# A change to a kernel

A Trainium2 kernel in Tile for eight cores. Each change is traced through the code before it is run; then its result is given, and at the end why.

## The inputs

From the reference program:

~~~python
D_MODEL = 2048
BATCH = 1
SEQ = 256
DEPTH = 1
CTX_LEN = 256
GRID_W = 64
MIX_WIDTH = D_MODEL
HYENA_WIDTH = MIX_WIDTH // 2
HYENA_GROUPS = 8
HYENA_PROJ = 3 * HYENA_WIDTH
FILTER_BANDS = 16
FILTER_EMB = 1 + 2 * FILTER_BANDS
FILTER_HIDDEN = 64
FILTER_TARGET = 1e-2
FILTER_FAST_PCT = 0.3
FILTER_SLOW_PCT = 1.5
GLA_HEADS = 8
GLA_DV = (MIX_WIDTH - HYENA_WIDTH) // GLA_HEADS
GLA_DK = GLA_DV // 2
GLA_QK = GLA_HEADS * GLA_DK
GLA_V = GLA_HEADS * GLA_DV
GLA_RANK = 16
GLA_GATE_TAU = 16.0
GLA_CHUNK = 64
GLA_STATE_COLS = GLA_QK + GLA_V + 2 * GLA_RANK
GLA_PROJ = GLA_STATE_COLS + GLA_QK + GLA_V
IN_WIDTH = HYENA_PROJ + GLA_PROJ
D_FF = 5632
NORM_EPS = 1e-6
kernel_name = 'hybrid_hyena_gla_dit_block'
~~~

The reference program's inputs, by name, type and shape, before any split over the cores:

~~~text
x: bfloat16 [1, 256, 2048]
c: bfloat16 [1, 2048]
ctx: bfloat16 [1, 256, 2048]
c_ctx: bfloat16 [2048]
w_mod: bfloat16 [1, 2048, 12288]
b_mod: bfloat16 [1, 12288]
g_attn: bfloat16 [1, 2048]
w_in: bfloat16 [1, 2048, 6176]
hy_conv: bfloat16 [1, 3, 3072]
hy_w1: bfloat16 [1, 33, 64]
hy_b1: bfloat16 [1, 64]
hy_freq: bfloat16 [1, 64]
hy_w2: bfloat16 [1, 64, 64]
hy_b2: bfloat16 [1, 64]
hy_w3: bfloat16 [1, 64, 2048]
hy_bias: bfloat16 [1, 1024]
hy_out_g: bfloat16 [1, 1024]
gla_wg_f: bfloat16 [1, 16, 512]
gla_bg_f: bfloat16 [1, 512]
gla_wg_b: bfloat16 [1, 16, 512]
gla_bg_b: bfloat16 [1, 512]
gla_out_g: bfloat16 [1, 128]
w_out: bfloat16 [1, 2048, 2048]
g_ffn: bfloat16 [1, 2048]
ffn_w_up: bfloat16 [1, 2048, 11264]
ffn_conv: bfloat16 [1, 3, 3, 5632]
ffn_w_down: bfloat16 [1, 5632, 2048]
g_final: bfloat16 [2048]
~~~

## The kernel

This version passes the check below. Parts that the changes do not touch are left out, as marked.

~~~python
import numpy as np
import ml_dtypes
import concourse.bass as bass
from concourse import mybir
from concourse.replica_groups import get_hbm_peer
BF = mybir.dt.bfloat16
F32 = mybir.dt.float32
U8 = mybir.dt.uint8
ACT = mybir.ActivationFunctionType
ALU = mybir.AluOpType
CORES = ("core_a", "core_b", "hbm")
SLICES = ("hbm", "core_a", "core_b")
GROUPS = [list(range(8))]
EPS = 1e-6
SIGMA = [4 * (r % 2) + r // 2 for r in range(8)]
PE_CONV = (2, 4, 5)
def input_shard_spec():
    last = lambda n, ax: (None,) * (n - 1) + (ax,)
    return {
        "x": last(3, "hbm"),
        "ctx": last(3, "hbm"),
        "w_in": (None, "hbm", None),
        "g_attn": last(2, SLICES),
        "g_ffn": last(2, SLICES),
        "g_final": last(1, SLICES),
        "w_out": last(3, SLICES),
        "hy_bias": last(2, CORES),
        "hy_out_g": last(2, CORES),
        "gla_wg_f": last(3, CORES),
        "gla_bg_f": last(2, CORES),
        "gla_wg_b": last(3, CORES),
        "gla_bg_b": last(2, CORES),
        "ffn_conv": last(4, CORES),
        "ffn_w_down": (None, CORES, None),
    }
def _constants():
# ... lines 37 to 44 left out
    def tiles(a):
        return a.reshape(2, 128, 256).transpose(1, 0, 2).reshape(128, 512)
    dft = np.concatenate([tiles(np.cos(ang)), tiles(np.sin(ang)), tiles(np.cos(ang).T), tiles(np.sin(ang).T)], axis=1).astype(bf)
    mask = (n[:, None] <= n[None, :]).astype(np.uint8)
    mask = np.concatenate([mask, mask], axis=1)
    pos = np.arange(256, dtype=np.float64)
    t = pos / 255
# ... lines 52 to 69 left out
def kernel(tc, ins, outs):
# ... lines 71 to 79 left out
    V, S, G, P, SP = nc.vector, nc.scalar, nc.gpsimd, nc.tensor, nc.sync
    pid_s, pid_g, pid_v, pid_a = SP.partition_id(), G.partition_id(), V.partition_id(), S.partition_id()
# ... lines 82 to 87 left out
    with tc.sbuf_pool(name="sb", bufs=1) as sb, tc.psum_pool(name="ps", bufs=4) as pp, tc.manual_schedule():
        BUFS = {"s16": 3, "s8": 7, "s4": 6, "t2": 5, "t1": 8, "tu": 6}
        def st(shape, dt=BF, name=None, tag=None):
            if tag is None:
                return sb.tile(shape, dt, name=name)
            return sb.tile(shape, dt, name=name, tag=tag, bufs=BUFS[tag])
        def bank(dt=F32, name="bank"):
            return pp.tile([128, 512 if dt == F32 else 1024], dt, name=name, tag="bank", bufs=4)
        def big(name):
            return pp.tile([128, 2, 512], F32, name=name, tag="big", bufs=2)
        def after(later, first):
            tc.add_manual_dep(later.ins, first.ins.name, mybir.DependencyInfo(mybir.DependencyClass.Sync, mybir.DependencyReason.DATA))
        queue = []
        def load(dst, src, depth=4, gate=None):
            d = SP.dma_start(out=dst, in_=src)
            if gate is not None:
                after(d, gate)
            if len(queue) >= depth:
                after(d, queue[-depth])
            queue.append(d)
            return d
        def flat(ap, p="p a b -> p (a b)"):
            return ap.rearrange(p)
        S.preload_act_table_set("silu_and_others")
        crow = st([32, 128], name="crow")
        S.dma_start(out=crow[0:16, :], in_=ins["c"].rearrange("a (k p) -> (a k) p", p=128))
        S.dma_start(out=crow[16:32, :], in_=ins["c_ctx"].rearrange("(k p) -> k p", p=128))
        csm = st([128, 256], name="csm")
        S.dma_start(out=csm[:], in_=c_small[:, :])
# ... lines 117 to 121 left out
        for dst, src in ((cin, cr), (xin, xr)):
# ... lines 123 to 125 left out
        wmod = ins["w_mod"].rearrange("a (k p) (s n) -> p (a k) s n", p=128, s=6)
        def load_mod(dst, sec, k0, k1, depth=4, gate=None):
            return load(dst, wmod[:, k0:k1, sec, bass.ds(slice_s, 256)], depth, gate)
        for s in (0, 1):
            load_mod(wm1[:, 0:8, s, :], s, 0, 8)
        cf = st([128, 129], F32, name="cf")
        G.dma_start(out=cf[:], in_=c_f32[:, :])
        identf, epst = cf[:, 0:128], cf[:, 128:129]
        bmod = st([1, 6, 256], name="bmod")
        G.dma_start(out=bmod[:], in_=ins["b_mod"].rearrange("a (s n) -> a s n", s=6)[:, :, bass.ds(slice_g, 256)])
        rowa = st([4, 128], name="rowa")
        G.dma_start(out=rowa[0:2, :], in_=ins["g_attn"].rearrange("a (j p) -> (a j) p", p=128))
        G.dma_start(out=rowa[2:4, :], in_=ins["g_ffn"].rearrange("a (j p) -> (a j) p", p=128))
        onesr = st([1, 128], name="onesr")
        V.memset(onesr[:], 1.0)
        onesf = st([8, 128], F32, name="onesf")
# ... lines 142 to 163 left out
        sqv = st([128, 1024], name="sqv", tag="t2")
        def square(col, src, eng):
            if eng is S:
                return S.activation(sqj[:], src, ACT.Square, accum_out=ssq[:, col:col + 1])
            return V.scalar_tensor_tensor(sqv[:], src, 1.0, src, ALU.mult, ALU.mult, accum_out=ssq[:, col:col + 1])
# ... lines 169 to 181 left out
        with tc.collective(replica_groups=GROUPS, shared_outs=[modall[:], ssall[:]], sems=2) as cc:
# ... lines 183 to 207 left out
            pm = bank(name="pm")
            def gemv(k0, k1):
                for k in range(k0, k1):
                    for b in range(4):
                        P.matmul(pm[:, 2 * b:2 * b + 2], lhsT=wm1[:, k, b // 2, (b % 2) * 128:(b % 2 + 1) * 128], rhs=sc[:, k:k + 17:16], start=(k == 0 and b == 0), stop=False, skip_group_check=True)
# ... lines 213 to 217 left out
            S.activation(rst[:], rst[:], ACT.Exp, scale=-0.5)
            def normalise(key, src, t, eng):
                pb = bank(BF)
                for k in range(8):
                    P.transpose(pb[:, k * 128:(k + 1) * 128], src[:, t, k * 128:(k + 1) * 128], ident)
                dst = xT[key][:, :, t * 128:(t + 1) * 128]
                if eng is S:
                    S.activation(dst, pb[:].rearrange("p (k n) -> p k n", k=8), ACT.Copy)
                else:
                    V.tensor_copy(dst, pb[:].rearrange("p (k n) -> p k n", k=8))
# ... lines 228 to 234 left out
            MAGIC = 12582912.0
            def sine(dst, src, bias):
                u = st([64, 256], F32, name="su", tag="t1")
                r = st([64, 256], F32, name="sr", tag="t1")
                V.tensor_scalar(u[:], src, bias, frq[:], ALU.add, ALU.mult)
                V.tensor_scalar(r[:], u[:], MAGIC, None, ALU.add)
                V.tensor_scalar(r[:], r[:], MAGIC, None, ALU.subtract)
                V.tensor_tensor(u[:], u[:], r[:], ALU.subtract)
                S.activation(dst, u[:], ACT.Sin, scale=6.283185)
# ... lines 244 to 267 left out
        wH = st([128, 3, 8, 256], name="wH", tag="s16")
        def load_in(dst, col, step, width, gate=None, split=1):
            n = 8 // split
            for k in range(0, 8, n):
                src = win[:, k:k + n, bass.ds(q_s * step + col, width)] if step else win[:, k:k + n, col:col + width]
                load(dst[:, k:k + n, :], src, gate=gate)
# ... lines 274 to 299 left out
        G.dma_start(out=pcore[:], in_=c_pcore[bass.ds(pid_g, 1), :, :].rearrange("a p n -> p (a n)"))
        G.dma_start(out=wg[0:16, 0:64], in_=ins["gla_wg_f"].rearrange("a k n -> (a k) n"))
        G.dma_start(out=wg[16:32, 64:128], in_=ins["gla_wg_b"].rearrange("a k n -> (a k) n"))
        G.dma_start(out=wg[32:33, 0:64], in_=ins["gla_bg_f"][:, :])
        G.dma_start(out=wg[32:33, 64:128], in_=ins["gla_bg_b"][:, :])
        hyb = st([1, 128], name="hyb")
        G.dma_start(out=hyb[:], in_=ins["hy_bias"][:, :])
        mask = st([128, 2, 128], U8, name="mask")
        G.dma_start(out=mask[:], in_=c_mask[:, :].rearrange("p (c n) -> p c n", c=2))
        crw = st([9, 704], name="crw")
        G.dma_start(out=crw[:], in_=ins["ffn_conv"].rearrange("a h w n -> (a h w) n"))
        dec = pcore[:, 0:512].rearrange("p (t n) -> p t n", t=2)
        qsel, ksel = pcore[:, 512:640], pcore[:, 640:768]
        def modulate(key, o):
            for k in range(8):
                q, j = k // 2, k % 2
                V.tensor_scalar(xT[key][:, k, :], xT[key][:, k, :], msel[:, q, 4 * j + o:4 * j + o + 1], msel[:, q, 4 * j + 2 + o:4 * j + 3 + o], ALU.mult, ALU.add)
# ... lines 317 to 319 left out
        for _ in range(3):
# ... lines 321 to 341 left out
        recG = st([128, 256], name="recG")
# ... lines 343 to 345 left out
        hall = [st([128, 8, 258], name="hall%d" % j, tag="s4") for j in range(2)]
        x1T = st([128, 2, 256], F32, name="x1T")
        ssa = st([8, 256], F32, name="ssa")
        ssm = st([1, 256], F32, name="ssm")
        mixer_outs = [recA, recB, recQ, recG] + recH + yall + hall + [ssa]
        with tc.collective(replica_groups=GROUPS, shared_outs=[a[:] for a in mixer_outs], sems=12) as cc:
            def swap(dst, src, sem):
                for arm in tc.SwitchCoreId([mybir.EngineType.Pool]):
                    pr = get_hbm_peer(arm.pa)
                    cc.remote_dma(dst, src, remote_sem=cc.sems[sem], pid=pr.peer_pid, routing_id=pr.peer_routing_id, dma_engine_mask=pr.peer_dma_mask)
                cc.wait_inc(cc.sems[sem], 16, acquire=[dst])
            def gather(dst, src, sem):
                inc = cc.remote_dma_broadcast_einops(dst, src, remote_sem=cc.sems[sem], repeat="R p f -> S p R f")
                cc.wait_inc(cc.sems[sem], inc, acquire=[dst])
            mem = lambda ap, i: ap.rearrange("p t (m n) -> p t m n", m=2)[:, :, bass.ds(i, 1), :].rearrange("p t m n -> p t (m n)")
            def pair_features(w):
                ph = bank()
                for m in range(2):
                    for k in range(8):
                        P.matmul(ph[:, m * 256:(m + 1) * 256], lhsT=w[:, k, m * 128:(m + 1) * 128], rhs=xx[:, k, :], start=(k == 0), stop=(k == 7))
                return ph
            def part(ph, i):
                return ph[:].rearrange("p (m n) -> p m n", m=2)[:, bass.ds(i, 1), :].rearrange("p m n -> p (m n)")
# ... lines 369 to 372 left out
            def features_half(ph, w, m):
                for k in range(8):
                    P.matmul(ph[:, m * 256:(m + 1) * 256], lhsT=w[:, k, m * 128:(m + 1) * 128], rhs=xx[:, k, :], start=(k == 0), stop=(k == 7))
            def hyena_evac(s, ph):
                S.activation(payH[:, s, :], part(ph, peer_a), ACT.Copy)
                swap(recH[s][:], payH[:, s, :], 4 + s)
                S.activation(ownH[:, s, :], part(ph, own_a), ACT.Copy)
            def hyena_conv(s):
                pv = bank()
                V.tensor_tensor(ownH[:, s, :], ownH[:, s, :], recH[s][:], ALU.add)
                for n, (tp, o, i) in enumerate(((1, slice(0, 256), slice(0, 256)), (0, slice(1, 256), slice(0, 255)), (2, slice(0, 255), slice(1, 256)))):
                    P.matmul(pv[:, o], lhsT=dgH[:, 3 * tp + s, :], rhs=ownH[:, s, i], start=(n == 0), stop=(n == 2), skip_group_check=True)
                return pv
# ... lines 386 to 444 left out
            A = st([128, 512], F32, name="A", tag="t2")
# ... lines 446 to 475 left out
            pv1 = hyena_conv(1)
            cv1 = st([128, 256], F32, name="cv1", tag="tu")
            S.activation(cv1[:], pv1[:, 0:256], ACT.Copy)
            zc = st([128, 256], name="zc")
            V.tensor_tensor(zc[:], pv2[:, 0:256], cv1[:], ALU.mult)
# ... lines 481 to 485 left out
            ka = st([128, 2, 128], name="ka")
            kb = st([128, 2, 2, 128], name="kb")
            pkv = pk[:].rearrange("p (r f c) -> p r f c", r=2, f=2)
            S.activation(ka[:], pkv[:, 0, :, :], ACT.Copy, scale=1.0 / 256)
            for i in range(2):
                S.activation(kb[:, :, i, :], pkv[:, 1, :, :], ACT.Copy, scale=(1.0 if i == 0 else -1.0) / 256)
            p_g = bank()
            features_half(p_g, wQ[:, :, 128:384], 0)
            S.activation(wc[:], A[:, 256:512], ACT.Exp, scale=sgn[:, 1:2], bias=rf[:, 0:1])
            pz = bank(BF)
            for t in range(2):
                P.transpose(pz[:, t * 128:(t + 1) * 128], zc[:, t * 128:(t + 1) * 128], ident)
            zT = st([128, 2, 128], name="zT")
            V.tensor_copy(zT[:], pz[:, 0:256].rearrange("p (t c) -> p t c", t=2))
            V.tensor_tensor(recQ[:], payQ[:], recQ[:], ALU.add)
            features_half(p_g, wQ[:, :, 128:384], 1)
            S.activation(payG[:], part(p_g, peer_a), ACT.Copy)
            swap(recG[:], payG[:], 3)
            S.activation(gs[:], part(p_g, own_a), ACT.Copy)
            pZ = bank()
            for f in range(2):
                for ri in range(2):
                    o = (f * 2 + ri) * 128
                    for t in range(2):
                        P.matmul(pZ[:, o:o + 128], lhsT=dft[:, ri, t, f * 128:(f + 1) * 128], rhs=zT[:, t, :], start=(t == 0), stop=(t == 1))
            pq2 = bank()
            P.matmul(pq2[:, 256:512], lhsT=ksel, rhs=recQ[:, 256:512], start=True, stop=True)
            P.matmul(pq2[:, 0:256], lhsT=qsel, rhs=recQ[:, 0:256], start=True, stop=True)
            qe = st([128, 256], name="qe")
            ke = st([128, 256], name="ke")
            V.tensor_tensor(ke[:], pq2[:, 256:512], ek[:], ALU.mult)
            V.tensor_tensor(qe[:], pq2[:, 0:256], eq[:], ALU.mult)
            S.activation(ec[:], ec[:], ACT.Exp)
            pm2 = big("pm2")
            def gemv2(i):
                s = (2, 4, 3)[i]
                for k in range(16):
                    for j in range(2):
                        P.matmul(pm2[:, 0, 2 * i + j:2 * i + j + 1], lhsT=wm2[s][:, k, j * 128:(j + 1) * 128], rhs=sc[:, k:k + 1], start=(i == 0 and k == 0 and j == 0), stop=False, skip_group_check=True)
                for j in range(2):
                    P.matmul(pm2[:, 0, 2 * i + j:2 * i + j + 1], lhsT=bmod[:, s, j * 128:(j + 1) * 128], rhs=onesr[:, 0:1], start=False, stop=(i == 2 and j == 1), skip_group_check=True)
            pv0 = hyena_conv(0)
            cv0 = st([128, 256], F32, name="cv0", tag="tu")
            S.activation(cv0[:], pv0[:, 0:256], ACT.Copy)
            gemv2(0)
            psf = big("pscore")
            for c in range(2):
                lo, hi = slice(c * 128, c * 128 + 64), slice(c * 128 + 64, (c + 1) * 128)
                al = slice(c * 128, (c + 1) * 128)
                F, B = slice(0, 64), slice(64, 128)
                P.matmul(psf[:, 0, hi], lhsT=ke[F, al], rhs=qe[F, hi], start=True, stop=True)
                P.matmul(psf[F, 0, lo], lhsT=ke[F, lo], rhs=qe[F, lo], start=True, stop=True)
                P.matmul(psf[B, 0, lo], lhsT=zb[F, :], rhs=qe[F, lo], start=True, stop=True)
                P.matmul(psf[:, 1, lo], lhsT=ke[B, al], rhs=qe[B, lo], start=True, stop=True)
                P.matmul(psf[B, 1, hi], lhsT=ke[B, hi], rhs=qe[B, hi], start=True, stop=True)
                P.matmul(psf[F, 1, hi], lhsT=zb[B, :], rhs=qe[B, hi], start=True, stop=True)
            sco = st([128, 2, 128], name="sco")
            S.activation(sco[:], psf[:, 1, 0:256].rearrange("p (c n) -> p c n", c=2), ACT.Copy)
            pw = bank(BF)
            for t in range(2):
                P.transpose(pw[:, t * 128:(t + 1) * 128], wc[:, t * 128:(t + 1) * 128], ident)
            for c in range(2):
                P.transpose(pw[:, 256 + c * 128:256 + (c + 1) * 128], ke[:, c * 128:(c + 1) * 128], ident)
            ya = st([128, 2, 2, 128], name="ya", tag="t1")
            yb = st([128, 2, 2, 128], name="yb", tag="t1")
            pZv = pZ[:].rearrange("p (f r c) -> p f r c", f=2, r=2)
            V.tensor_tensor(ya[:], pZv, ka[:].unsqueeze(2).to_broadcast([128, 2, 2, 128]), ALU.mult)
            for r in range(2):
                V.tensor_tensor(yb[:, :, r, :], pZv[:, :, 1 - r, :], kb[:, :, r, :], ALU.mult)
            eg = st([128, 256], F32, name="eg", tag="t1")
            G.tensor_tensor(gs[:], gs[:], recG[:], ALU.add)
            kw = st([128, 2, 2, 64], name="kw")
            V.tensor_tensor(kw[:], pw[:, 0:256].rearrange("p (t d c) -> p t d c", t=2, d=2), ckv[:, :, 0:64].unsqueeze(2).to_broadcast([128, 2, 2, 64]), ALU.mult)
            V.copy_predicated(sco[:], mask[:], psf[:, 0, 0:256].rearrange("p (c n) -> p c n", c=2))
            S.activation(eg[:], gs[:], ACT.Abs)
            keT = st([128, 2, 64], name="keT")
            for c in range(2):
                S.activation(keT[:, c, :], pw[:, 256 + c * 192:256 + c * 192 + 64], ACT.Copy)
            S.activation(eg[:], eg[:], ACT.Exp, scale=-1.0)
            py = bank()
            n = 0
            for y in (ya, yb):
                for f in range(2):
                    for r in range(2):
                        P.matmul(py[:, 0:256], lhsT=y[:, f, r, :], rhs=dft[:, 2 + r, f, :], start=(n == 0), stop=(n == 7))
                        n += 1
            pus = big("pstate")
            for t in range(2):
                P.matmul(pus[:, 0, 0:128], lhsT=kw[:, t, :, :].rearrange("p d c -> p (d c)"), rhs=ckv[:, t, 64:192], start=(t == 0), stop=(t == 1))
            for c in range(2):
                P.matmul(pus[c * 64:(c + 1) * 64, 1, 0:128], lhsT=keT[:, c, :], rhs=xv[:, c, :], start=True, stop=True)
            Tt = st([128, 2, 128], name="Tt")
            for c in range(2):
                S.activation(Tt[:, c, :], pus[:, 0, 0:128], ACT.Copy, scale=ec[:, c:c + 1])
            ut2 = st([128, 128], F32, name="ut2", tag="t1")
            V.tensor_scalar(ut2[:], pus[:, 1, 0:128], ec[:, 2:3], ec[:, 3:4], ALU.mult, ALU.mult)
            V.tensor_tensor(Tt[0:64, 1, :], ut2[0:64, :], Tt[0:64, 1, :], ALU.add)
            V.tensor_tensor(Tt[64:128, 0, :], ut2[64:128, :], Tt[64:128, 0, :], ALU.add)
            S.activation(eg[:], eg[:], ACT.Ln, bias=1.0)
            def group_sq(src, nm):
                sq = st([128, 256], name="sq" + nm, tag="t1")
                S.activation(sq[:], src, ACT.Square)
                pn = bank()
                P.matmul(pn[:, 0:256], lhsT=ones, rhs=sq[:], start=True, stop=True)
                return pn
            def group_rstd(pn, nm):
                r = st([128, 256], F32, name="r" + nm, tag="t1")
                S.activation(r[:], pn[:, 0:256], ACT.Ln, bias=epst)
                S.activation(r[:], r[:], ACT.Exp, scale=-0.5)
                return r
            hy = st([128, 256], F32, name="hy", tag="t1")
            V.tensor_tensor(hy[:], py[:, 0:256], cv0[:], ALU.mult)
            pnh = group_sq(hy[:], "h")
            gemv2(1)
            V.scalar_tensor_tensor(eg[:], gs[:], 0.0, eg[:], ALU.min, ALU.subtract)
            S.activation(eg[:], eg[:], ACT.Exp)
            V.tensor_tensor(gs[:], gs[:], eg[:], ALU.mult)
            po = bank()
            for c in range(2):
                sl = slice(c * 128, (c + 1) * 128)
                P.matmul(po[:, sl], lhsT=xv[:, c, :], rhs=sco[:, c, :], start=True, stop=False)
                P.matmul(po[:, sl], lhsT=Tt[:, c, :], rhs=qe[:, sl], start=False, stop=True)
            pno = group_sq(po[:, 0:256], "o")
            rh = group_rstd(pnh, "h")
            V.scalar_tensor_tensor(ymine[:, 0, :], hy[:], prm2[:, 9:10], rh[:], ALU.mult, ALU.mult)
            gather(yall[0][:], ymine[:, 0, :], 7)
            ro = group_rstd(pno, "o")
            V.scalar_tensor_tensor(gs[:], po[:, 0:256], prm2[:, 10:11], gs[:], ALU.mult, ALU.mult)
            V.tensor_tensor(ymine[:, 1, :], gs[:], ro[:], ALU.mult)
            gather(yall[1][:], ymine[:, 1, :], 8)
            gemv2(2)
            mod2 = st([128, 3, 2], F32, name="mod2")
            V.tensor_copy(mod2[:], pm2[:, 0, 0:6].rearrange("p (s j) -> p s j", s=3))
            V.scalar_tensor_tensor(mod2[:, 1, :], mod2[:, 1, :], 1.0, prm[:, 2:4], ALU.add, ALU.mult)
            pxt = bank(BF)
            for j in range(2):
                for t in range(2):
                    P.transpose(pxt[:, j * 256 + t * 128:j * 256 + (t + 1) * 128], xsl[:, t, j * 128:(j + 1) * 128], ident)
            xsT = st([128, 2, 256], name="xsT")
            S.activation(xsT[:], pxt[:, 0:512].rearrange("p (j n) -> p j n", j=2), ACT.Copy)
            pcw = bank(BF)
            for i in range(6):
                m = 128 if i < 5 else 64
                P.transpose(pcw[0:m, i * 10:i * 10 + 9], crw[:, i * 128:i * 128 + m], ident[0:9, 0:9])
            cw = st([128, 6, 9], F32, name="cw")
            V.tensor_copy(cw[:, 0:5, :], pcw[:, 0:50].rearrange("p (i t) -> p i t", t=10)[:, :, 0:9])
            V.tensor_copy(cw[0:64, 5, :], pcw[0:64, 50:59])
            pwarm2 = big("pwarm2")
            for _ in range(9):
                P.matmul(pwarm2[:, 0, :], lhsT=zer[:, 0:128], rhs=zer[:], start=True, stop=True)
            gfin = st([128, 256], name="gfin")
            load(gfin[:], ins["g_final"].rearrange("(a n) -> a n", a=1).to_broadcast([128, 256]))
            wup = ins["ffn_w_up"].rearrange("a (k p) (s n) -> p (a k) s n", p=128, s=2)
            wUA = st([128, 16, 2, 256], name="wUA", tag="s16")
            for s in range(2):
                for k in range(0, 16, 4):
                    load(wUA[:, k:k + 4, s, :], wup[:, k:k + 4, s, bass.ds(pid_s * 704, 256)])
            wUB = []
            for h in range(2):
                w = st([128, 8, 2, 448], name="wUB%d" % h, tag="s16")
                for s in range(2):
                    for k in range(0, 8, 2):
                        load(w[:, k:k + 2, s, :], wup[:, 8 * h + k:8 * h + k + 2, s, bass.ds(pid_s * 704 + 256, 448)])
                wUB.append(w)
            pO = [bank(), bank()]
            for half, w0 in ((0, 0), (1, 8)):
                for j in range(2):
                    for R in range(8):
                        P.matmul(pO[j][:, 0:256], lhsT=wO[:, w0 + R, j * 128:(j + 1) * 128], rhs=yall[half][:, R, :], start=(half == 0 and R == 0), stop=(half == 1 and R == 7))
            V.tensor_copy(hm[:, :, 256], mod2[:, 2, :])
            incs = []
            sq1 = st([128, 2, 256], name="sq1", tag="t1")
            pss = bank()
            for j in range(2):
                V.scalar_tensor_tensor(x1T[:, j, :], pO[j][:, 0:256], mod2[:, 0, j:j + 1], xsT[:, j, :], ALU.mult, ALU.add)
                V.tensor_scalar(hm[:, j, 0:256], x1T[:, j, :], mod2[:, 1, j:j + 1], None, ALU.mult)
                incs.append(cc.remote_dma_broadcast_einops(hall[j][:], hm[:, j, :], remote_sem=cc.sems[9 + j], repeat="R p f -> S p R f"))
                S.activation(sq1[:, j, :], x1T[:, j, :], ACT.Square)
                P.matmul(pss[0:1, 0:256], lhsT=ones[:, 0:1], rhs=sq1[:, j, :], start=(j == 0), stop=(j == 1))
            for _ in range(10):
                P.matmul(pwarm2[:, 0, :], lhsT=zer[:, 0:128], rhs=zer[:], start=True, stop=True)
            V.tensor_scalar(ssm[:], pss[0:1, 0:256], 128.0, None, ALU.mult)
            incs.append(cc.remote_dma_broadcast_einops(ssa[:], ssm[:], remote_sem=cc.sems[11], repeat="R p f -> S (R p) f"))
            for i, dst in enumerate((hall[0], hall[1], ssa)):
                cc.wait_inc(cc.sems[9 + i], incs[i], acquire=[dst[:]])
        wdn = ins["ffn_w_down"].rearrange("a r n -> (a r) n")
        wD = [st([128, 2, 2048], name="wD%d" % i, tag="s8") for i in range(3)]
        wGf = st([128, 16, 256], name="wGf", tag="s8")
        dg = st([128, 27, 128], name="dg", tag="s8")
        for n_, i in enumerate(PE_CONV):
            m = 128 if i < 5 else 64
            for t in range(9):
                G.tensor_scalar(dg[0:m, n_ * 9 + t, 0:m], ident[0:m, 0:m], cw[0:m, i, t:t + 1], None, ALU.mult)
        prs = bank()
        P.matmul(prs[:, 0:256], lhsT=onesf[:], rhs=ssa[:], start=True, stop=True)
        r2 = st([128, 256], F32, name="r2")
        S.activation(r2[:], prs[:, 0:256], ACT.Ln, bias=epst)
        last_r2 = S.activation(r2[:], r2[:], ACT.Exp, scale=-0.5)
        for i in range(6):
            m = 128 if i < 5 else 64
            load(wD[i // 2][0:m, i % 2, :], wdn[i * 128:i * 128 + m, :], gate=last_r2 if i == 0 else None)
        for k in range(0, 16, 8):
            load_mod(wGf[:, k:k + 8, :], 5, k, k + 8)
        x1k = st([128, 2, 256], F32, name="x1k", tag="t2")
        px = bank()
        for t in range(2):
            for j in range(2):
                P.transpose(px[:, t * 256 + j * 128:t * 256 + (j + 1) * 128], x1T[:, j, t * 128:(t + 1) * 128], identf)
        S.activation(x1k[:], px[:].rearrange("p (t n) -> p t n", t=2), ACT.Copy)
        S.preload_act_table_set("silu_and_others")
        hid = []
        def up(i, sec, dst, m):
            n = 0
            for j in range(2):
                for R in range(8):
                    k = 2 * SIGMA[R] + j
                    if i < 2:
                        lhsT = wUA[:, k, sec, i * 128:(i + 1) * 128]
                    else:
                        lhsT = wUB[k // 8][:, k % 8, sec, (i - 2) * 128:(i - 2) * 128 + m]
                    P.matmul(dst, lhsT=lhsT, rhs=hall[j][:, R, 0:257], start=(n == 0), stop=(n == 15))
                    n += 1
        def up_tile(i):
            m = 128 if i < 5 else 64
            pa = bank()
            up(i, 0, pa[0:m, 0:257], m)
            pu = bank()
            up(i, 1, pu[0:m, 0:257], m)
            return pa, pu
        def evacuate(i, pa, pu):
            m = 128 if i < 5 else 64
            ab = sb.tile([128, 2], F32, name="ab", tag="ab", bufs=3)
            S.activation(ab[0:m, 0:1], pa[0:m, 256:257], ACT.Copy)
            S.activation(ab[0:m, 1:2], pu[0:m, 256:257], ACT.Copy)
            at = st([128, 256], F32, name="at", tag="tu")
            an = sb.tile([128, 4, 64], BF, name="an", tag="an", bufs=2)
            V.tensor_tensor(at[0:m, :], pa[0:m, 0:256], r2[0:m, :], ALU.mult)
            S.activation(an[0:m].rearrange("p r c -> p (r c)"), at[0:m, :], ACT.Identity, bias=ab[0:m, 0:1])
            ut = st([128, 256], F32, name="ut", tag="tu")
            V.tensor_tensor(ut[0:m, :], pu[0:m, 0:256], r2[0:m, :], ALU.mult)
            return ab, an, ut
        def conv_gate(i, ab, an, ut):
            m = 128 if i < 5 else 64
            sl_ = st([128, 256], F32, name="sl_", tag="tu")
            taps = []
            for tp in (4, 0, 1, 2, 3, 5, 6, 7, 8):
                dr, dc = tp // 3 - 1, tp % 3 - 1
                r0, r1 = max(0, -dr), 4 - max(0, dr)
                c0, c1 = max(0, -dc), 64 - max(0, dc)
                taps.append((tp, (slice(0, m), slice(r0, r1), slice(c0, c1)), (slice(0, m), slice(r0 + dr, r1 + dr), slice(c0 + dc, c1 + dc))))
            if i in PE_CONV:
                pcv = bank()[:, 0:256] if i == 5 else big("pconv")[:, 0, 0:256]
                pcr = pcv.rearrange("p (r c) -> p r c", r=4)
                n0 = PE_CONV.index(i) * 9
                for n_, (tp, o, s) in enumerate(taps):
                    P.matmul(pcr[o], lhsT=dg[0:m, n0 + tp, 0:m], rhs=an[s], start=(n_ == 0), stop=(n_ == 8), skip_group_check=True)
                S.activation(sl_[0:m, :], pcv[0:m, :], ACT.Silu)
            else:
                acc = st([128, 256], F32, name="acc", tag="tu")
                accr = acc[:].rearrange("p (r c) -> p r c", r=4)
                S.activation(accr[0:m], an[0:m], ACT.Copy, scale=cw[0:m, i, 4:5])
                for tp, o, s in taps[1:]:
                    V.scalar_tensor_tensor(accr[o], an[s], cw[0:m, i, tp:tp + 1], accr[o], ALU.mult, ALU.add)
                S.activation(sl_[0:m, :], acc[0:m, :], ACT.Silu)
            h = st([128, 256], name="hid%d" % i)
            V.scalar_tensor_tensor(h[0:m, :], ut[0:m, :], ab[0:m, 1:2], sl_[0:m, :], ALU.add, ALU.mult)
            hid.append(h)
        prev = None
        for i in range(6):
            cur = up_tile(i)
            if prev is not None:
                conv_gate(i - 1, *evacuate(i - 1, *prev))
            prev = cur
        last = evacuate(5, *prev)
# ... lines 760 to 764 left out
        with tc.collective(replica_groups=GROUPS, shared_outs=[r[:] for r in rcv + fa + sa_], sems=6) as cc:
            for t in range(2):
                if t == 0:
                    b2 = [big("acc0"), big("acc1")]
                    accs = [b2[c // 2][:, c % 2, :] for c in range(4)]
                else:
                    accs = [bank()[:] for _ in range(4)]
                for i in range(6):
                    m = 128 if i < 5 else 64
                    if t == 0 and i == 4:
                        conv_gate(5, *last)
                    for c in range(4):
                        P.matmul(accs[c], lhsT=hid[i][0:m, t * 128:(t + 1) * 128], rhs=wD[i // 2][0:m, i % 2, c * 512:(c + 1) * 512], start=(i == 0), stop=(i == 5))
                for c in range(4):
                    s0 = 2 * ((2 * c) % 4) + c // 2
                    dst, src = pay[t][:, s0:s0 + 3:2, :], accs[c].rearrange("p (a n) -> p a n", a=2)
                    if c % 2 == 0:
                        S.activation(dst, src, ACT.Copy)
                    else:
                        V.tensor_copy(dst, src)
                inc = cc.remote_dma_broadcast_einops(rcv[t][:], pay[t][:], remote_sem=cc.sems[t], rearrange="R p S f -> S p R f")
                cc.wait_inc(cc.sems[t], inc, acquire=[rcv[t][:]])
                if t == 0:
                    S.preload_act_table_set("natural_log_exp_and_others")
                    pgf = bank()
                    for k in range(16):
                        P.matmul(pgf[:, 0:256], lhsT=sc[:, k:k + 1].to_broadcast([128, 128]), rhs=wGf[:, k, :], start=(k == 0), stop=False)
                    P.matmul(pgf[:, 0:256], lhsT=onesr[:], rhs=bmod[:, 5, :], start=False, stop=True)
                    S.activation(gfb[:], pgf[:, 0:256], ACT.Copy)
            incs = []
            for t in range(2):
                pd = bank()
                for R in range(8):
                    P.matmul(pd[:, 0:256], lhsT=ident, rhs=rcv[t][:, R, :], start=(R == 0), stop=(R == 7))
                x2 = st([128, 256], F32, name="x2_%d" % t, tag="t1")
                V.tensor_tensor(x2[:], pd[:, 0:256], gfb[:], ALU.mult)
                V.tensor_tensor(x2[:], x2[:], x1k[:, t, :], ALU.add)
                j2 = st([128, 256], name="j2_%d" % t, tag="t1")
                s2 = st([128, 1], F32, name="s2_%d" % t)
                S.activation(j2[:], x2[:], ACT.Square, accum_out=s2[:])
                fm = st([128, 256], name="fm%d" % t)
                V.tensor_tensor(fm[:], x2[:], gfin[:], ALU.mult)
                incs.append(cc.remote_dma_broadcast_einops(fa[t][:], fm[:], remote_sem=cc.sems[2 + 2 * t], repeat="R p f -> S p R f"))
                incs.append(cc.remote_dma_broadcast_einops(sa_[t][:], s2[:], remote_sem=cc.sems[3 + 2 * t], repeat="R p f -> S p R f"))
            for t in range(2):
                cc.wait_inc(cc.sems[2 + 2 * t], incs[2 * t], acquire=[fa[t][:]])
                cc.wait_inc(cc.sems[3 + 2 * t], incs[2 * t + 1], acquire=[sa_[t][:]])
        for t in range(2):
            tot = st([128, 1], F32, name="tot%d" % t)
            V.tensor_reduce(tot[:], sa_[t][:], mybir.AxisListType.XY, ALU.add)
            S.activation(tot[:], tot[:], ACT.Ln, scale=1.0 / 2048, bias=epst)
            S.activation(tot[:], tot[:], ACT.Exp, scale=-0.5)
# ... lines 817 to 820 left out
~~~

## The check

Each version is built for the chip and then run in the instruction-level simulator with its race detector on. The run must end, and the outputs must be finite and agree with the reference within bounds. A version can fail by a data race, a semaphore race, a deadlock, NaN or inf, wrong values, a read of memory that it has not written, or a refusal by the build. The simulator fills memory that was never written with NaN and refuses most reads of bytes that still belong to an earlier tile. Tile gives a tile its slot at its first write; tiles of one tag take their slots in the order in which the code first writes them, while other ready work may be reordered; a deadlock over slots is found when the kernel is built. The race detector takes semaphore waits and drains, with what follows from them, as order. Queue order serves between TensorE's matmuls and transposes, except in the row-tile case below; on another engine it does not order a compute instruction's write after an earlier compute instruction's read, whatever the distance. It also counts as data races, when nothing orders them, two engines on one PSUM bank and 32-partition quadrant, reads included; two matmuls from different row tiles of one tiling mode into one bank and quadrant; and two Pool instructions in which different Q7 cores both read or both write the same 16 partitions, the cores being counted from each operand's start partition. A wait on an engine's compute instruction covers its earlier compute instructions. Most reads of SBUF or PSUM bytes last written under another tensor's name are refused, padding included.

## Change 1, to the kernel above

~~~diff
--- before.py
+++ after.py
@@ -13,7 +13,8 @@
 GROUPS = [list(range(8))]
 EPS = 1e-6
 SIGMA = [4 * (r % 2) + r // 2 for r in range(8)]
-PE_CONV = (2, 4, 5)
+PE_CONV = (4, 5)
+POOL_CONV = ()
 def input_shard_spec():
     last = lambda n, ax: (None,) * (n - 1) + (ax,)
     return {
@@ -511,11 +512,6 @@
             pq2 = bank()
             P.matmul(pq2[:, 256:512], lhsT=ksel, rhs=recQ[:, 256:512], start=True, stop=True)
             P.matmul(pq2[:, 0:256], lhsT=qsel, rhs=recQ[:, 0:256], start=True, stop=True)
-            qe = st([128, 256], name="qe")
-            ke = st([128, 256], name="ke")
-            V.tensor_tensor(ke[:], pq2[:, 256:512], ek[:], ALU.mult)
-            V.tensor_tensor(qe[:], pq2[:, 0:256], eq[:], ALU.mult)
-            S.activation(ec[:], ec[:], ACT.Exp)
             pm2 = big("pm2")
             def gemv2(i):
                 s = (2, 4, 3)[i]
@@ -524,10 +520,12 @@
                         P.matmul(pm2[:, 0, 2 * i + j:2 * i + j + 1], lhsT=wm2[s][:, k, j * 128:(j + 1) * 128], rhs=sc[:, k:k + 1], start=(i == 0 and k == 0 and j == 0), stop=False, skip_group_check=True)
                 for j in range(2):
                     P.matmul(pm2[:, 0, 2 * i + j:2 * i + j + 1], lhsT=bmod[:, s, j * 128:(j + 1) * 128], rhs=onesr[:, 0:1], start=False, stop=(i == 2 and j == 1), skip_group_check=True)
-            pv0 = hyena_conv(0)
-            cv0 = st([128, 256], F32, name="cv0", tag="tu")
-            S.activation(cv0[:], pv0[:, 0:256], ACT.Copy)
             gemv2(0)
+            qe = st([128, 256], name="qe")
+            ke = st([128, 256], name="ke")
+            V.tensor_tensor(ke[:], pq2[:, 256:512], ek[:], ALU.mult)
+            V.tensor_tensor(qe[:], pq2[:, 0:256], eq[:], ALU.mult)
+            S.activation(ec[:], ec[:], ACT.Exp)
             psf = big("pscore")
             for c in range(2):
                 lo, hi = slice(c * 128, c * 128 + 64), slice(c * 128 + 64, (c + 1) * 128)
@@ -546,22 +544,28 @@
                 P.transpose(pw[:, t * 128:(t + 1) * 128], wc[:, t * 128:(t + 1) * 128], ident)
             for c in range(2):
                 P.transpose(pw[:, 256 + c * 128:256 + (c + 1) * 128], ke[:, c * 128:(c + 1) * 128], ident)
+            pv0 = hyena_conv(0)
             ya = st([128, 2, 2, 128], name="ya", tag="t1")
             yb = st([128, 2, 2, 128], name="yb", tag="t1")
             pZv = pZ[:].rearrange("p (f r c) -> p f r c", f=2, r=2)
             V.tensor_tensor(ya[:], pZv, ka[:].unsqueeze(2).to_broadcast([128, 2, 2, 128]), ALU.mult)
-            for r in range(2):
-                V.tensor_tensor(yb[:, :, r, :], pZv[:, :, 1 - r, :], kb[:, :, r, :], ALU.mult)
-            eg = st([128, 256], F32, name="eg", tag="t1")
-            G.tensor_tensor(gs[:], gs[:], recG[:], ALU.add)
             kw = st([128, 2, 2, 64], name="kw")
             V.tensor_tensor(kw[:], pw[:, 0:256].rearrange("p (t d c) -> p t d c", t=2, d=2), ckv[:, :, 0:64].unsqueeze(2).to_broadcast([128, 2, 2, 64]), ALU.mult)
-            V.copy_predicated(sco[:], mask[:], psf[:, 0, 0:256].rearrange("p (c n) -> p c n", c=2))
-            S.activation(eg[:], gs[:], ACT.Abs)
             keT = st([128, 2, 64], name="keT")
             for c in range(2):
                 S.activation(keT[:, c, :], pw[:, 256 + c * 192:256 + c * 192 + 64], ACT.Copy)
-            S.activation(eg[:], eg[:], ACT.Exp, scale=-1.0)
+            cv0 = st([128, 256], F32, name="cv0", tag="tu")
+            S.activation(cv0[:], pv0[:, 0:256], ACT.Copy)
+            for r in range(2):
+                V.tensor_tensor(yb[:, :, r, :], pZv[:, :, 1 - r, :], kb[:, :, r, :], ALU.mult)
+            V.copy_predicated(sco[:], mask[:], psf[:, 0, 0:256].rearrange("p (c n) -> p c n", c=2))
+            eg = st([128, 256], F32, name="eg", tag="t1")
+            G.tensor_tensor(gs[:], gs[:], recG[:], ALU.add)
+            pus = big("pstate")
+            for t in range(2):
+                P.matmul(pus[:, 0, 0:128], lhsT=kw[:, t, :, :].rearrange("p d c -> p (d c)"), rhs=ckv[:, t, 64:192], start=(t == 0), stop=(t == 1))
+            for c in range(2):
+                P.matmul(pus[c * 64:(c + 1) * 64, 1, 0:128], lhsT=keT[:, c, :], rhs=xv[:, c, :], start=True, stop=True)
             py = bank()
             n = 0
             for y in (ya, yb):
@@ -569,11 +573,6 @@
                     for r in range(2):
                         P.matmul(py[:, 0:256], lhsT=y[:, f, r, :], rhs=dft[:, 2 + r, f, :], start=(n == 0), stop=(n == 7))
                         n += 1
-            pus = big("pstate")
-            for t in range(2):
-                P.matmul(pus[:, 0, 0:128], lhsT=kw[:, t, :, :].rearrange("p d c -> p (d c)"), rhs=ckv[:, t, 64:192], start=(t == 0), stop=(t == 1))
-            for c in range(2):
-                P.matmul(pus[c * 64:(c + 1) * 64, 1, 0:128], lhsT=keT[:, c, :], rhs=xv[:, c, :], start=True, stop=True)
             Tt = st([128, 2, 128], name="Tt")
             for c in range(2):
                 S.activation(Tt[:, c, :], pus[:, 0, 0:128], ACT.Copy, scale=ec[:, c:c + 1])
@@ -581,6 +580,8 @@
             V.tensor_scalar(ut2[:], pus[:, 1, 0:128], ec[:, 2:3], ec[:, 3:4], ALU.mult, ALU.mult)
             V.tensor_tensor(Tt[0:64, 1, :], ut2[0:64, :], Tt[0:64, 1, :], ALU.add)
             V.tensor_tensor(Tt[64:128, 0, :], ut2[64:128, :], Tt[64:128, 0, :], ALU.add)
+            S.activation(eg[:], gs[:], ACT.Abs)
+            S.activation(eg[:], eg[:], ACT.Exp, scale=-1.0)
             S.activation(eg[:], eg[:], ACT.Ln, bias=1.0)
             def group_sq(src, nm):
                 sq = st([128, 256], name="sq" + nm, tag="t1")
@@ -596,7 +597,6 @@
             hy = st([128, 256], F32, name="hy", tag="t1")
             V.tensor_tensor(hy[:], py[:, 0:256], cv0[:], ALU.mult)
             pnh = group_sq(hy[:], "h")
-            gemv2(1)
             V.scalar_tensor_tensor(eg[:], gs[:], 0.0, eg[:], ALU.min, ALU.subtract)
             S.activation(eg[:], eg[:], ACT.Exp)
             V.tensor_tensor(gs[:], gs[:], eg[:], ALU.mult)
@@ -606,6 +606,7 @@
                 P.matmul(po[:, sl], lhsT=xv[:, c, :], rhs=sco[:, c, :], start=True, stop=False)
                 P.matmul(po[:, sl], lhsT=Tt[:, c, :], rhs=qe[:, sl], start=False, stop=True)
             pno = group_sq(po[:, 0:256], "o")
+            gemv2(1)
             rh = group_rstd(pnh, "h")
             V.scalar_tensor_tensor(ymine[:, 0, :], hy[:], prm2[:, 9:10], rh[:], ALU.mult, ALU.mult)
             gather(yall[0][:], ymine[:, 0, :], 7)
@@ -631,7 +632,7 @@
             V.tensor_copy(cw[:, 0:5, :], pcw[:, 0:50].rearrange("p (i t) -> p i t", t=10)[:, :, 0:9])
             V.tensor_copy(cw[0:64, 5, :], pcw[0:64, 50:59])
             pwarm2 = big("pwarm2")
-            for _ in range(9):
+            for _ in range(6):
                 P.matmul(pwarm2[:, 0, :], lhsT=zer[:, 0:128], rhs=zer[:], start=True, stop=True)
             gfin = st([128, 256], name="gfin")
             load(gfin[:], ins["g_final"].rearrange("(a n) -> a n", a=1).to_broadcast([128, 256]))
@@ -662,7 +663,7 @@
                 incs.append(cc.remote_dma_broadcast_einops(hall[j][:], hm[:, j, :], remote_sem=cc.sems[9 + j], repeat="R p f -> S p R f"))
                 S.activation(sq1[:, j, :], x1T[:, j, :], ACT.Square)
                 P.matmul(pss[0:1, 0:256], lhsT=ones[:, 0:1], rhs=sq1[:, j, :], start=(j == 0), stop=(j == 1))
-            for _ in range(10):
+            for _ in range(7):
                 P.matmul(pwarm2[:, 0, :], lhsT=zer[:, 0:128], rhs=zer[:], start=True, stop=True)
             V.tensor_scalar(ssm[:], pss[0:1, 0:256], 128.0, None, ALU.mult)
             incs.append(cc.remote_dma_broadcast_einops(ssa[:], ssm[:], remote_sem=cc.sems[11], repeat="R p f -> S (R p) f"))
@@ -671,88 +672,97 @@
         wdn = ins["ffn_w_down"].rearrange("a r n -> (a r) n")
         wD = [st([128, 2, 2048], name="wD%d" % i, tag="s8") for i in range(3)]
         wGf = st([128, 16, 256], name="wGf", tag="s8")
-        dg = st([128, 27, 128], name="dg", tag="s8")
+        dg = st([128, 18, 128], name="dg", tag="s8")
         for n_, i in enumerate(PE_CONV):
             m = 128 if i < 5 else 64
             for t in range(9):
                 G.tensor_scalar(dg[0:m, n_ * 9 + t, 0:m], ident[0:m, 0:m], cw[0:m, i, t:t + 1], None, ALU.mult)
-        prs = bank()
-        P.matmul(prs[:, 0:256], lhsT=onesf[:], rhs=ssa[:], start=True, stop=True)
-        r2 = st([128, 256], F32, name="r2")
-        S.activation(r2[:], prs[:, 0:256], ACT.Ln, bias=epst)
-        last_r2 = S.activation(r2[:], r2[:], ACT.Exp, scale=-0.5)
-        for i in range(6):
-            m = 128 if i < 5 else 64
-            load(wD[i // 2][0:m, i % 2, :], wdn[i * 128:i * 128 + m, :], gate=last_r2 if i == 0 else None)
-        for k in range(0, 16, 8):
-            load_mod(wGf[:, k:k + 8, :], 5, k, k + 8)
-        x1k = st([128, 2, 256], F32, name="x1k", tag="t2")
-        px = bank()
-        for t in range(2):
-            for j in range(2):
-                P.transpose(px[:, t * 256 + j * 128:t * 256 + (j + 1) * 128], x1T[:, j, t * 128:(t + 1) * 128], identf)
-        S.activation(x1k[:], px[:].rearrange("p (t n) -> p t n", t=2), ACT.Copy)
-        S.preload_act_table_set("silu_and_others")
         hid = []
-        def up(i, sec, dst, m):
-            n = 0
-            for j in range(2):
-                for R in range(8):
-                    k = 2 * SIGMA[R] + j
-                    if i < 2:
-                        lhsT = wUA[:, k, sec, i * 128:(i + 1) * 128]
-                    else:
-                        lhsT = wUB[k // 8][:, k % 8, sec, (i - 2) * 128:(i - 2) * 128 + m]
-                    P.matmul(dst, lhsT=lhsT, rhs=hall[j][:, R, 0:257], start=(n == 0), stop=(n == 15))
-                    n += 1
+        def weights(i, k, sec):
+            if i < 2:
+                return wUA[:, k, sec, i * 128:(i + 1) * 128]
+            if i < 5:
+                return wUB[k // 8][:, k % 8, sec, (i - 2) * 128:(i - 1) * 128]
+            return wUB[k // 8][:, k % 8, :, 384:448]
+        def up(i, js, parts):
+            for j in js:
+                for sec, dst in parts:
+                    for R in range(8):
+                        P.matmul(dst, lhsT=weights(i, 2 * SIGMA[R] + j, sec), rhs=hall[j][:, R, 0:257], start=(j == 0 and R == 0), stop=(j == 1 and R == 7))
         def up_tile(i):
-            m = 128 if i < 5 else 64
             pa = bank()
-            up(i, 0, pa[0:m, 0:257], m)
+            if i == 5:
+                up(i, (0, 1), ((0, pa[:, 0:257]),))
+                return pa, pa
             pu = bank()
-            up(i, 1, pu[0:m, 0:257], m)
+            if i == 0:
+                up(i, (0, 1), ((0, pa[:, 0:257]), (1, pu[:, 0:257])))
+            else:
+                up(i, (0, 1), ((0, pa[:, 0:257]),))
+                up(i, (0, 1), ((1, pu[:, 0:257]),))
             return pa, pu
+        def ranges(i):
+            return (slice(0, 128), slice(0, 128)) if i < 5 else (slice(0, 64), slice(64, 128))
         def evacuate(i, pa, pu):
-            m = 128 if i < 5 else 64
+            ra, ru = ranges(i)
             ab = sb.tile([128, 2], F32, name="ab", tag="ab", bufs=3)
-            S.activation(ab[0:m, 0:1], pa[0:m, 256:257], ACT.Copy)
-            S.activation(ab[0:m, 1:2], pu[0:m, 256:257], ACT.Copy)
+            S.activation(ab[ra, 0:1], pa[ra, 256:257], ACT.Copy)
+            S.activation(ab[ru, 1:2], pu[ru, 256:257], ACT.Copy)
             at = st([128, 256], F32, name="at", tag="tu")
-            an = sb.tile([128, 4, 64], BF, name="an", tag="an", bufs=2)
-            V.tensor_tensor(at[0:m, :], pa[0:m, 0:256], r2[0:m, :], ALU.mult)
-            S.activation(an[0:m].rearrange("p r c -> p (r c)"), at[0:m, :], ACT.Identity, bias=ab[0:m, 0:1])
+            an = sb.tile([128, 4, 64], BF, name="an", tag="an", bufs=3)
+            V.tensor_tensor(at[ra, :], pa[ra, 0:256], r2[ra, :], ALU.mult)
+            S.activation(an[ra].rearrange("p r c -> p (r c)"), at[ra, :], ACT.Identity, bias=ab[ra, 0:1])
             ut = st([128, 256], F32, name="ut", tag="tu")
-            V.tensor_tensor(ut[0:m, :], pu[0:m, 0:256], r2[0:m, :], ALU.mult)
+            V.tensor_tensor(ut[ru, :], pu[ru, 0:256], r2[ru, :], ALU.mult)
             return ab, an, ut
         def conv_gate(i, ab, an, ut):
-            m = 128 if i < 5 else 64
+            ra, ru = ranges(i)
             sl_ = st([128, 256], F32, name="sl_", tag="tu")
             taps = []
             for tp in (4, 0, 1, 2, 3, 5, 6, 7, 8):
                 dr, dc = tp // 3 - 1, tp % 3 - 1
                 r0, r1 = max(0, -dr), 4 - max(0, dr)
                 c0, c1 = max(0, -dc), 64 - max(0, dc)
-                taps.append((tp, (slice(0, m), slice(r0, r1), slice(c0, c1)), (slice(0, m), slice(r0 + dr, r1 + dr), slice(c0 + dc, c1 + dc))))
+                taps.append((tp, (slice(r0, r1), slice(c0, c1)), (slice(r0 + dr, r1 + dr), slice(c0 + dc, c1 + dc))))
             if i in PE_CONV:
                 pcv = bank()[:, 0:256] if i == 5 else big("pconv")[:, 0, 0:256]
                 pcr = pcv.rearrange("p (r c) -> p r c", r=4)
                 n0 = PE_CONV.index(i) * 9
                 for n_, (tp, o, s) in enumerate(taps):
-                    P.matmul(pcr[o], lhsT=dg[0:m, n0 + tp, 0:m], rhs=an[s], start=(n_ == 0), stop=(n_ == 8), skip_group_check=True)
-                S.activation(sl_[0:m, :], pcv[0:m, :], ACT.Silu)
+                    P.matmul(pcr[(ru,) + o], lhsT=dg[ra, n0 + tp, ra], rhs=an[(ra,) + s], start=(n_ == 0), stop=(n_ == 8), skip_group_check=True)
+                S.activation(sl_[ru, :], pcv[ru, :], ACT.Silu)
             else:
                 acc = st([128, 256], F32, name="acc", tag="tu")
                 accr = acc[:].rearrange("p (r c) -> p r c", r=4)
-                S.activation(accr[0:m], an[0:m], ACT.Copy, scale=cw[0:m, i, 4:5])
+                S.activation(accr[ra], an[ra], ACT.Copy, scale=cw[ra, i, 4:5])
+                eng = G if i in POOL_CONV else V
                 for tp, o, s in taps[1:]:
-                    V.scalar_tensor_tensor(accr[o], an[s], cw[0:m, i, tp:tp + 1], accr[o], ALU.mult, ALU.add)
-                S.activation(sl_[0:m, :], acc[0:m, :], ACT.Silu)
+                    eng.scalar_tensor_tensor(accr[(ra,) + o], an[(ra,) + s], cw[ra, i, tp:tp + 1], accr[(ra,) + o], ALU.mult, ALU.add)
+                S.activation(sl_[ra, :], acc[ra, :], ACT.Silu)
             h = st([128, 256], name="hid%d" % i)
-            V.scalar_tensor_tensor(h[0:m, :], ut[0:m, :], ab[0:m, 1:2], sl_[0:m, :], ALU.add, ALU.mult)
+            V.scalar_tensor_tensor(h[ru, :], ut[ru, :], ab[ru, 1:2], sl_[ru, :], ALU.add, ALU.mult)
             hid.append(h)
         prev = None
         for i in range(6):
             cur = up_tile(i)
+            if i == 0:
+                prs = bank()
+                P.matmul(prs[:, 0:256], lhsT=onesf[:], rhs=ssa[:], start=True, stop=True)
+                r2 = st([128, 256], F32, name="r2")
+                S.activation(r2[:], prs[:, 0:256], ACT.Ln, bias=epst)
+                last_r2 = S.activation(r2[:], r2[:], ACT.Exp, scale=-0.5)
+                for i in range(6):
+                    m = 128 if i < 5 else 64
+                    load(wD[i // 2][128 - m:128, i % 2, :], wdn[i * 128:i * 128 + m, :], gate=last_r2 if i == 0 else None)
+                for k in range(0, 16, 8):
+                    load_mod(wGf[:, k:k + 8, :], 5, k, k + 8)
+                x1k = st([128, 2, 256], F32, name="x1k", tag="t2")
+                px = bank()
+                for t in range(2):
+                    for j in range(2):
+                        P.transpose(px[:, t * 256 + j * 128:t * 256 + (j + 1) * 128], x1T[:, j, t * 128:(t + 1) * 128], identf)
+                S.activation(x1k[:], px[:].rearrange("p (t n) -> p t n", t=2), ACT.Copy)
+                S.preload_act_table_set("silu_and_others")
             if prev is not None:
                 conv_gate(i - 1, *evacuate(i - 1, *prev))
             prev = cur
@@ -774,7 +784,7 @@
                     if t == 0 and i == 4:
                         conv_gate(5, *last)
                     for c in range(4):
-                        P.matmul(accs[c], lhsT=hid[i][0:m, t * 128:(t + 1) * 128], rhs=wD[i // 2][0:m, i % 2, c * 512:(c + 1) * 512], start=(i == 0), stop=(i == 5))
+                        P.matmul(accs[c], lhsT=hid[i][128 - m:128, t * 128:(t + 1) * 128], rhs=wD[i // 2][128 - m:128, i % 2, c * 512:(c + 1) * 512], start=(i == 0), stop=(i == 5))
                 for c in range(4):
                     s0 = 2 * ((2 * c) % 4) + c // 2
                     dst, src = pay[t][:, s0:s0 + 3:2, :], accs[c].rearrange("p (a n) -> p a n", a=2)
~~~

### Trace

1. The hunks in order.
- `PE_CONV = (4, 5)` and `POOL_CONV = ()`: tile 2's convolution leaves TensorE.
- `qe`, `ke` and the `ec` Exp move below `gemv2(0)`; `hyena_conv(0)` moves below the `pw` transposes, `cv0` below `keT`.
- `kw` and `keT` move ahead of `yb`; `pus` (tag big) moves ahead of `py` (tag bank); the first writes of `eg` (tag t1) move below `ut2`; `gemv2(1)` moves below `pno`.
- The `pwarm2` counts become 6 and 7.
- `dg` shrinks to 18 blocks (tag s8). `weights`/`up` are rewritten, and tile 5 becomes one 128-column product with the gate half on partitions 0-63 and the up half on 64-127. `an` gets 3 buffers.
- `prs`, `r2`, the `wD`/`wGf` loads, `x1k`, `px` and the Silu preload move behind `up_tile(0)`.
- The down product reads `hid[i][128 - m:128]` and `wD[...][128 - m:128]`.

2. Tag "bank", 4 slots, mixer part. First writes are now p_g, pz, pZ, pq2, pw, pv0, py, pnh, po, pno. pw can reuse p_g's slot after `payG` and `gs` are copied out, both earlier on ScalarE. pv0 can reuse pz's after `V.tensor_copy(zT[:]...`. py waits at most for pZ's readers, `ya` and `yb`, which it needs as operands anyway. pnh can use pq2's (readers `ke`, `qe`), po pw's (readers `kw`, `keT`), pno pv0's (reader `cv0`). pnh is held until `group_rstd(pnh, "h")`, behind pno, so py, pnh, po and pno are four live at most. It fits.

3. Tag "big", 2 slots, from pm2 on: pm2, pscore, pstate, pwarm2, pconv, acc0, acc1. Does this wait close a cycle now that `pus` precedes `py`? The readers are the ScalarE copy into `sco` and `V.copy_predicated(sco[:], mask[:], psf[:, 0, ...`. VectorE's order is ke, qe, the ownH add, ya, kw, yb, copy_predicated. Those need pq2, recH[0], pZ, pw and psf, all written on TensorE before `pus`. ScalarE reaches sco, keT and cv0, needing psf, pw and pv0, also before. There is no cycle.

4. `hyena_conv(0)` adds recH[0] into ownH on VectorE. Its swap is launched in `hyena_evac`, whose call is in the omitted lines; the add only moves later, so its producer stays ahead. `ownH` feeds only the conv matmuls, and `cv0` follows `pv0` and precedes `hy`.

5. Are `ec` and `eg` still written before use? `S.activation(ec[:], ec[:], ACT.Exp)` still comes before `Tt` and `ut2`. For `eg`, `G.tensor_tensor(gs...)`, Abs, Exp, Ln, then VectorE's `ALU.min, ALU.subtract` keep their order. The t1 order becomes ya, yb, ut2, eg, hy, sqh, sqo, rh, ro: eight slots, and ro, the ninth, takes ya's, finished with py. No read of eg precedes the Abs.

6. `gemv2(1)` after `pno`: the only start=True on pm2 is i=0, k=0, j=0 in `gemv2(0)`, and the columns 2i+j are disjoint. As the Trainium skill's PSUM page states, later matmuls without `first_mm` overwrite where bits are clear and add where set. The first k overwrites, the rest add. Values stand; `gemv2(2)` still carries the stop. The fewer warm matmuls touch only pwarm2, which nobody reads.

7. `up` by hand. For i=0: j=0, pa with R=0..7 (start at R=0), pu with R=0..7, then j=1 the same, stop at R=7. pa and pu are separate banks, so the two open groups cannot clear each other. For i=3 all of pa runs, then pu; the K index is `2 * SIGMA[R] + j` as before. Sixteen products per output remain.

8. Tile 5: `wUB[k // 8][:, k % 8, :, 384:448]` is [128, 2, 64], steps 448 and 1, 128 columns. Old columns were (5-2)*128 = 384 to 448 in each section, so a lands on partitions 0-63, u on 64-127. The operand keeps partitions in dim 0 and has two later dims, which the SBUF page's operand form of start address plus step/count pairs can hold. Elsewhere `kw` is flattened before use as lhsT, but there the merge is contiguous. Whether the builder insists on a two-dim lhsT is not printed; this remains a risk.

9. Evacuating tile 5: `ab[ra, 0:1]` on 0-63, `ab[ru, 1:2]` on 64-127, `an[0:64]`, `ut[64:128]`. The conv uses `lhsT=dg[0:64, n0 + tp, 0:64]`, n0 = 9, blocks 9..17 of 18, written by the Pool loop with n_=1, m=64. Output `pcr[64:128]` is column tile 64, a legal start. The centre tap comes first, covers all 256 columns and starts the group; the other eight add. `h[64:128]` takes ut, ab and sl_ all from 64-127, so the VectorE inputs share a quadrant, and every one of those bytes is written.

10. ScalarE and VectorE both read one pa bank for tile 5, as with any earlier tile. The Tile layer serialises same-bank pairs of two engines, so these reads are ordered.

11. Down product for i=5: `hid[5][64:128]` with `wD[2][64:128, 1, :]`, loaded from rows 640:704 into `wD[i // 2][128 - m:128, ...]`. Rows match. The unwritten halves, hid[5][0:64] and wD[2][0:64, 1], are never read; for i<5, 128-m is 0. Does a K=64 matmul at row 64 race with the K=128 ones in the same accs bank? The PSUM rule concerns different row tiles of one tiling mode; 128 rows and 64 rows are different modes, and only one 64-row tile writes each accs bank within its life. For t=1 a bank last used by pcv (rows 0-63) is taken only after ScalarE's Silu read it. No same-mode pair is left unordered.

12. The moved block: the inner `for i in range(6)` overwrites the outer i. At trip 0 it leaves i=5, then `if prev is not None` is false, so nothing uses it; the outer loop sets i=1 next. `gate=last_r2 if i == 0` uses the inner i, first load only. `r2` is written before `evacuate(0)` at trip 1.

13. Banks there: pa0, pu0, prs, px fill four slots. pa1 waits for prs's Ln and pu1 for px's copy; both ScalarE reads depend only on earlier TensorE work. At trip 2, pa2 takes pa0's slot after `evacuate(0)`. Before pa0, pO and pss drain to VectorE inside the collective. The Silu preload still follows the r2 Exp.

14. Tile 2 now uses `acc` in tag tu: per tile at, ut, acc, sl_ are four of six slots, released by h. `cw[ra, 2, tp]` is written for i<5. The in-place taps are same-engine accesses that Tile tracks. `an` grows by 512 bytes per partition; dg's shrink does not lower the s8 slot, set by wD at 8192. The total cannot be formed from the printed lines.

15. Weighing: no fault was found. The riskiest new access is tile 5's split over partition halves, closed by `hid[i][128 - m:128]` paired with `wD[i // 2][128 - m:128, ...]`. Residual doubts are the three-dim lhsT, the unseen space total and the row-64 tile in accs. The forecast is a pass.

Verdict before the run: it passes the check (chance of passing: 77 in 100).

### Result

The version was refused by the build.

~~~text
AssertionError: matmul: the stationary operand (lhsT) lowers to [[7168, 128], [448, 2], [1, 64]], which must be a [K, M] pattern with exactly one free dimension (got 3 dims including the partition dim); slice or rearrange lhsT so its free dims merge (the compiler back end: "RHS AP can only have one free dimension")
~~~

## Trying a fix

The build refuses this stationary operand, whose two free dimensions do not merge. Step 8 described this pattern but left its legality open. `wUB` is allocated as `[128, 8, 2, 448]`: its row is 8 * 2 * 448 = 7168 elements, and its sections lie 448 apart. The change's line `return wUB[k // 8][:, k % 8, :, 384:448]` therefore gives `[[7168, 128], [448, 2], [1, 64]]`. The gap of 384 columns between the two runs prevents a merge. A repair can put the last 64 gate and 64 up columns side by side. Storing each `k` as 448 gate columns, then up 384:448, then up 0:384 makes them columns 384:512. Two 64-column products would also be accepted by shape, but would give up tile 5's single product. The other printed `lhsT` operands have one free dimension.

~~~diff
--- before.py
+++ after.py
@@ -644,8 +644,8 @@
             wUB = []
             for h in range(2):
-                w = st([128, 8, 2, 448], name="wUB%d" % h, tag="s16")
-                for s in range(2):
+                w = st([128, 8, 896], name="wUB%d" % h, tag="s16")
+                for s, lo_, off, wid in ((0, 0, 256, 448), (1, 512, 256, 384), (1, 448, 640, 64)):
                     for k in range(0, 8, 2):
-                        load(w[:, k:k + 2, s, :], wup[:, 8 * h + k:8 * h + k + 2, s, bass.ds(pid_s * 704 + 256, 448)])
+                        load(w[:, k:k + 2, lo_:lo_ + wid], wup[:, 8 * h + k:8 * h + k + 2, s, bass.ds(pid_s * 704 + off, wid)])
                 wUB.append(w)
             pO = [bank(), bank()]
@@ -683,6 +683,6 @@
                 return wUA[:, k, sec, i * 128:(i + 1) * 128]
             if i < 5:
-                return wUB[k // 8][:, k % 8, sec, (i - 2) * 128:(i - 1) * 128]
-            return wUB[k // 8][:, k % 8, :, 384:448]
+                return wUB[k // 8][:, k % 8, sec * 512 + (i - 2) * 128:sec * 512 + (i - 1) * 128]
+            return wUB[k // 8][:, k % 8, 384:512]
         def up(i, js, parts):
             for j in js:
~~~

Tile 5 now reads one run of 128 columns, gate on output partitions 0-63 and up on 64-127. Tiles 2 to 4 read gate from 0 and up from 512, so every column keeps its meaning. A row still holds 7168 elements, so the space is unchanged. Eight more loads join the chained queue. The refusal may have hidden a race from the moved mixer lines or tile 5's row halves; the recount found none, so a pass is likelier. Chance of passing: 77 in 100.

The patched version passed the check.

The pass confirms that both new `lhsT` patterns are accepted, that the relaid columns reach the right products, and that the hidden race the forecast feared did not show; the patched version was not run on a chip. The patch cures the fault for the check and keeps tile 5's single product. It gives up no part of the change; the cost is eight more loads. No other printed place needs the same mend.

## Why change 1 failed

The deciding rule comes from the message: a matmul's stationary operand must lower to a [K, M] pattern with exactly one free dimension. Two free dims of more than one element each count as one only where the outer step equals the inner step times the inner count. Before the change, tile 5 was taken as two products with `sec` fixed, as in `wUB[k // 8][:, k % 8, sec, (i - 2) * 128:(i - 2) * 128 + m]`, so no operand spanned the two sections.

On a chip. The build refuses this version, so no program exists and nothing reaches a chip.

The trace in hindsight. Step 8 stopped short. It derived the exact access, "[128, 2, 64], steps 448 and 1", correctly, and then leaned on the SBUF page's general operand form, which "can hold" two later dims. That form bounds operands at large; a matmul's `lhsT` is held to the stricter rule above. The step left the builder's demand as "a risk"; step 15 repeated the doubt, yet ranked tile 5's split over partition halves as the riskiest access and forecast a pass, and both judgements were wrong.

The printed code pointed the other way: every printed `lhsT` of the passing kernel has one free dim, and `kw` alone is flattened, by `rearrange("p d c -> p (d c)")`, which merges because it is contiguous.

Step 3 has a slip that did not decide the result: it lists recH[0] among what TensorE writes, but `swap` fills it by remote DMA. The patched version keeps the moved mixer lines and tile 5's split over partition halves, and it passed.

To carry over. When a change fuses two column blocks into one matmul, write the lhsT slice as step and count pairs and check that its free dims merge into one: the outer step must equal the inner step times its count.
